# A change to a kernel

A Trainium2 kernel in Tile. Each change is traced through the code before it is run; then its result is given, and at the end why.

## The inputs

From the reference program:

~~~python
D_MODEL = 2048
BATCH = 1
SEQ = 256
DEPTH = 2
N_EVEN = (DEPTH + 1) // 2
N_ODD = DEPTH // 2
BLOCK = 128
ROPE_THETA = 10000.0
NORM_EPS = 1e-6
A_HEAD_DIM = 128
A_HEADS = D_MODEL // 2 // A_HEAD_DIM
A_WIDTH = A_HEADS * A_HEAD_DIM
A_PATTERNS = ((128, 1), (512, 4), (2048, 16))
B_WIDTH = D_MODEL // 2
B_BLOCKS = 8
B_BLOCK_DIM = B_WIDTH // B_BLOCKS
B_CONV = 4
LRU_C = 8.0
EVEN_IN = 3 * A_WIDTH + 2 * B_WIDTH
EVEN_MIX = A_WIDTH + B_WIDTH
C_HEAD_DIM = 64
C_HEADS = D_MODEL // 2 // C_HEAD_DIM
C_KV_HEADS = C_HEADS // 8
C_GROUP = C_HEADS // C_KV_HEADS
C_WIDTH = C_HEADS * C_HEAD_DIM
C_KV_WIDTH = C_KV_HEADS * C_HEAD_DIM
C_WINDOW = 128
D_WIDTH = D_MODEL // 2
D_GROUP_DIM = 16
D_GROUPS = D_WIDTH // D_GROUP_DIM
D_STATE = 64
ODD_IN = C_WIDTH + 2 * C_KV_WIDTH + D_WIDTH
ODD_MIX = C_WIDTH + D_WIDTH
D_FF = ((8 * D_MODEL // 3 + 127) // 128) * 128
FFN_CONV = 3
kernel_name = 'hybrid_dilated_lru_swa_s5_trunk'
F32 = jnp.float32
~~~

## The kernel

This version passes the check below. Parts that the changes do not touch are left out, as marked.

~~~python
import math
from contextlib import ExitStack
import numpy as np
import concourse.bass as bass
import concourse.tile as tile
from concourse import mybir
from concourse._compat import with_exitstack
F32 = mybir.dt.float32
F32R = mybir.dt.float32r
BF16 = mybir.dt.bfloat16
I32 = mybir.dt.int32
AF = mybir.ActivationFunctionType
ALU = mybir.AluOpType
PSUM = bass.MemoryType.PSUM
P = 128
D = 2048
T = 256
KT = D // P
EPS = 1e-6
NEG = -1.0e30
FLOOR = -3.0e38
DFF = 5504
FT = DFF // P
SEGS = (22, 21)
A_SCALE = 128.0 ** -0.5
C_SCALE = 64.0 ** -0.5
MAGIC = 12582912.0
# ... lines 28 to 32 left out
def split8(n):
    m = -(-n // 8)
    res, o = [], 0
    for j in range(m):
        c = n // m + (j < n % m)
        res.append((o, c))
        o += c
    return res
@with_exitstack
def trunk(ctx: ExitStack, tc: tile.TileContext, a: dict, out: bass.AP):
    nc = tc.nc
    V, S, G, PE, DMA = nc.vector, nc.scalar, nc.gpsimd, nc.tensor, nc.sync
    cst = ctx.enter_context(tc.tile_pool(name="cst", bufs=1))
    sb = ctx.enter_context(tc.tile_pool(name="sb", bufs=1))
    pp = ctx.enter_context(tc.tile_pool(name="pp", bufs=1, space=PSUM))
    uid = [0]
    def nm(s):
        uid[0] += 1
        return f"{s}_{uid[0]}"
    def t1(shape=(P, T), dtype=F32):
        return sb.tile(list(shape), dtype, tag="t1", name=nm("t1"), bufs=16)
    def t2(shape=(P, 512), dtype=F32):
        return sb.tile(list(shape), dtype, tag="t2", name=nm("t2"), bufs=48)
    def sm(shape=(P, 128), dtype=F32):
        return sb.tile(list(shape), dtype, tag="sm", name=nm("sm"), bufs=6)
    def act_tile():
        return t2((P, 2, T), F32R)
    def f32_tiles():
        t = t2((P, 2, T))
        return [t[:, 0, :], t[:, 1, :]]
    def psm():
        return pp.tile([P, 2, T], F32, tag="mm", name=nm("mm"), bufs=2)
    def pss():
        return pp.tile([P, 512], F32, tag="sp", name=nm("sp"), bufs=4)
    def psx():
        return pp.tile([P, 512], F32, tag="sx", name=nm("sx"), bufs=2)
    def const(name, shape, dtype=F32, src=None):
        t = cst.tile(list(shape), dtype, name="c_" + name)
        DMA.dma_start(t, a[name] if src is None else src)
        return t
    def mm(o, l, r, start, stop, **kw):
        PE.matmul(o, l, r, start=start, stop=stop, skip_group_check=True, **kw)
    x = [cst.tile([P, T], F32, name=f"x{i}") for i in range(KT)]
    cond = cst.tile([P, D], F32, name="cond")
    DMA.dma_start(cond, a["c"].to_broadcast([P, D]))
    ada_b = [const(f"ada_b{l}", (P, 96)) for l in range(2)]
    for i in range(KT):
        DMA.dma_start(x[i], a["xT"][:, i, :])
    norm_g = const("norm_g", (P, 5, KT))
    ident = const("ident", (P, P))
    inv = const("inv", (P, 2))
# ... lines 84 to 90 left out
    def load_positions():
        posi = t1(dtype=I32)
        DMA.dma_start(posi, a["positions"].to_broadcast([P, T]))
        return posi
    posi = load_positions()
    ones = cst.tile([P, P], F32, name="ones")
    V.memset(ones, 1.0)
    epsb = cst.tile([P, 1], F32, name="epsb")
    V.memset(epsb, EPS)
    neg1 = cst.tile([P, 1], F32, name="neg1")
# ... lines 101 to 105 left out
        V.scalar_tensor_tensor(th, th, 1.0, cs, op0=ALU.add, op1=ALU.mult)
        V.tensor_scalar_mul(cs, th, 0.5)
    mods = [cst.tile([P, 96], F32, name=f"mods{l}") for l in range(2)]
    def ada_tile(l, j):
        w = sb.tile([P, D], F32, tag="w", name=nm("ada"), bufs=3)
        DMA.dma_start(w, a["adaT"][l, j])
        V.tensor_tensor_reduce(out=w, in0=w, in1=cond, scale=1.0, scalar=0.0, op0=ALU.mult,
                               op1=ALU.add, accum_out=mods[l][:, j:j + 1])
    ada_left = []
    for l, q in ((0, 2), (0, 4), (0, 3), (0, 5), (1, 1), (1, 0), (1, 2), (1, 4), (1, 3), (1, 5)):
        ada_left += [(l, q * KT + i) for i in range(KT)]
    ada_done = [0]
    ada_quota = [0.0]
    def ada_fill(n):
        ada_quota[0] += n
        while ada_quota[0] >= 1.0 and ada_done[0] < len(ada_left):
            ada_quota[0] -= 1.0
            ada_tile(*ada_left[ada_done[0]])
            ada_done[0] += 1
    def ada_upto(n):
        while ada_done[0] < n:
            ada_tile(*ada_left[ada_done[0]])
            ada_done[0] += 1
    def bias_mods(l, q):
        m = mods[l][:, q * KT:(q + 1) * KT]
        V.tensor_tensor(m, m, ada_b[l][:, q * KT:(q + 1) * KT], op=ALU.add)
        return m
    def norm_affine(l, q, g):
        sh = bias_mods(l, q)
        sc = bias_mods(l, q + 1)
        A = cst.tile([P, KT], F32, name=nm("A"))
        V.scalar_tensor_tensor(A, sc, 1.0, norm_g[:, g, :], op0=ALU.add, op1=ALU.mult)
        return A, sh
    def rms():
        acc = t1()
        for i in range(KT):
            if i == 0:
                S.activation(acc, x[i], AF.Square)
            else:
                sq = t1()
                S.activation(sq, x[i], AF.Square)
                V.tensor_tensor(acc, acc, sq, op=ALU.add)
        ps = pss()
        mm(ps[:, :T], ones, acc, True, True)
        rt = t1()
        S.activation(rt, ps[:, :T], AF.Sqrt, bias=epsb, scale=1.0 / D)
        r = t1()
        V.reciprocal(r, rt)
        return r
    def modulated(A, sh):
        r = rms()
        return [modulated_tile(i, r, A, sh) for i in range(KT)]
    def modulated_tile(i, r, A, sh):
        t = t1()
        V.scalar_tensor_tensor(t, x[i], A[:, i:i + 1], r, op0=ALU.mult, op1=ALU.mult)
        o = act_tile()
        S.activation(o[:, 0, :], t, AF.Identity, bias=sh[:, i:i + 1])
        V.scalar_tensor_tensor(o[:, 1, :], t, sh[:, i:i + 1], o[:, 0, :].bitcast(F32),
                               op0=ALU.add, op1=ALU.subtract)
        return o
    def split_to(o, src):
        S.copy(o[:, 0, :], src)
        V.tensor_tensor(o[:, 1, :], src, o[:, 0, :].bitcast(F32), op=ALU.subtract)
    def pieces(src, n):
        w = sb.tile([P, D], F32, tag="w", name=nm("w"), bufs=3)
        DMA.dma_start(w[:, :n], src[:, :n])
        res = []
        for o in range(0, n, 1024):
            m = min(1024, n - o)
            hi = sb.tile([P, 1024], F32R, tag="hi", name=nm("hi"), bufs=4)
            lo = sb.tile([P, 1024], F32R, tag="lo", name=nm("lo"), bufs=4)
            S.copy(hi[:, :m], w[:, o:o + m])
            V.tensor_tensor(lo[:, :m], w[:, o:o + m], hi[:, :m].bitcast(F32), op=ALU.subtract)
            res.append((hi, lo))
        return res
    def group(srcs, acts):
        ps = psm()
        k, nk = 0, sum(n for _, n in srcs)
        for src, n in srcs:
            pc = pieces(src, n * 256)
            for kk in range(n):
                hi, lo = pc[kk // 4]
                xa = acts[k]
                for m in range(2):
                    c = slice((kk % 4) * 256 + m * P, (kk % 4) * 256 + m * P + P)
                    mm(ps[:, m, :], hi[:, c], xa[:, 0, :], k == 0 and m == 0, False)
                    mm(ps[:, m, :], hi[:, c], xa[:, 1, :], False, False)
                    mm(ps[:, m, :], lo[:, c], xa[:, 0, :], False, k == nk - 1)
                k += 1
        return ps
    def group_f32(src, acts):
        ps = psm()
        nk = len(acts)
        w = sb.tile([P, D], F32, tag="w", name=nm("w"), bufs=3)
        DMA.dma_start(w[:, :nk * T], src[:, :nk * T])
        for k in range(nk):
            for m in range(2):
                mm(ps[:, m, :], w[:, k * T + m * P:k * T + m * P + P], acts[k], k == 0 and m == 0, k == nk - 1)
        return ps
    def slab(src, n, xa, first, last, pv, pg):
        w = sb.tile([P, D], F32, tag="w", name=nm("w"), bufs=3)
        DMA.dma_start(w[:, :n], src)
        hl = []
        for o in range(0, n, 1024):
            c = min(1024, n - o)
            hi = sb.tile([P, 1024], F32R, tag="hi", name=nm("hi"), bufs=4)
            lo = sb.tile([P, 1024], F32R, tag="lo", name=nm("lo"), bufs=4)
            S.copy(hi[:, :c], w[:, o:o + c])
            V.tensor_tensor(lo[:, :c], w[:, o:o + c], hi[:, :c].bitcast(F32), op=ALU.subtract)
            hl.append((hi, lo))
        for i, o in enumerate(pv):
            hi, lo = hl[0]
            cs, bs = slice((i // 2) * 512, (i // 2) * 512 + 512), slice((i % 2) * P, (i % 2) * P + P)
            mm(o, xa[:, 0, bs], hi[:, cs], first, False)
            mm(o, xa[:, 1, bs], hi[:, cs], False, False)
            mm(o, xa[:, 0, bs], lo[:, cs], False, last)
        for i, o in enumerate(pg):
            c = i * T + (1024 if pv else 0)
            hi, lo = hl[c // 1024]
            for m in range(2):
                cs = slice(c % 1024 + m * P, c % 1024 + m * P + P)
                mm(o[:, m, :], hi[:, cs], xa[:, 0, :], first and m == 0, False)
                mm(o[:, m, :], hi[:, cs], xa[:, 1, :], False, False)
                mm(o[:, m, :], lo[:, cs], xa[:, 0, :], False, last)
    def out_proj(name, g0, gate, acts, quota, chunked=False):
        f32 = acts[0].dtype == F32
        sp = split8(len(acts))
        for g in range(8):
            srcs = [(a[name][g0 + g * len(sp) + i], n) for i, (_, n) in enumerate(sp)]
            ps = group_f32(srcs[0][0], acts) if f32 else group(srcs, acts)
            for m in range(2):
                i = 2 * g + m
                xi, pi = x[i], ps[:, m, :]
                if chunked:
                    xi, pi = xi.rearrange("p (c j) -> p j c", j=4), pi.rearrange("p (j c) -> p j c", j=4)
                V.scalar_tensor_tensor(xi, pi, gate[:, i:i + 1], xi, op0=ALU.mult, op1=ALU.add)
            ada_fill(quota)
        return g0 + 8 * len(sp)
    def reduce_2pi(ang, tmp):
        V.tensor_scalar(tmp, ang, 1.0 / (2 * math.pi), MAGIC, op0=ALU.mult, op1=ALU.add)
        V.tensor_scalar_sub(tmp, tmp, MAGIC)
        for c in (C1, C2, C3):
            V.scalar_tensor_tensor(ang, tmp, -c, ang, op0=ALU.mult, op1=ALU.add)
    def sin_cos1(sn, cm, ang):
        S.activation(sn, ang, AF.Sin)
        S.activation(cm, ang, AF.Sin, scale=0.5)
        V.scalar_tensor_tensor(cm, cm, -2.0, cm, op0=ALU.mult, op1=ALU.mult)
    r0 = rms()
    A0, sh0 = cst.tile([P, KT], F32, name="A0"), mods[0][:, 0:KT]
    b1 = cst.tile([P, KT], F32, name="b1")
    V.tensor_scalar_add(b1, ada_b[0][:, KT:2 * KT], 1.0)
    def banks():
        return [p.rearrange("p a t -> p (a t)") for p in (psm(), psm())] + [pss() for _ in range(4)] + [psx()]
    ada_first = [(k, q) for k in range(KT) for q in (1, 0)]
    ready = [0]
    def ada_start(n):
        while ready[0] < min(n, 2 * KT):
            k, q = ada_first[ready[0]]
            c = slice(k, k + 1)
            ada_tile(0, q * KT + k)
            if q == 1:
                V.scalar_tensor_tensor(A0[:, c], mods[0][:, KT + k:KT + k + 1], b1[:, c], norm_g[:, 0, c],
                                       op0=ALU.add, op1=ALU.mult)
            else:
                V.tensor_tensor(sh0[:, c], sh0[:, c], ada_b[0][:, c], op=ALU.add)
                h.append(modulated_tile(k, r0, A0, sh0))
            ready[0] += 1
    h = []
    slabs = (("ev_a", 1792, 4, 3), ("ev_b", 1792, 0, 7), ("ev_c", 1536, 0, 6))
    part = []
    for si, (name, n, nv, ng) in enumerate(slabs):
        p = banks()[:nv + ng]
        for k in range(8):
            ada_start(2 * k + 2 if si == 0 else 16 + (8 * (si - 1) + k + 1) * 10 // 16)
            slab(a[name][k], n, h[k], k == 0, k == 7, p[:nv], [b.rearrange("p (a t) -> p a t", a=2) for b in p[nv:]])
        for b in p:
            o = t2()
            S.copy(o, b)
            part.append(o)
    def slab_rest(si):
        name, n, nv, ng = slabs[si]
        p = banks()[:nv + ng]
        for k in range(8, KT):
            ada_start(2 * k + 2)
            slab(a[name][k], n, h[k], k == 8, k == 15, p[:nv], [b.rearrange("p (a t) -> p a t", a=2) for b in p[nv:]])
        res = part[7 * si:7 * si + nv + ng]
        for o, b in zip(res, p):
            V.tensor_tensor(o, b, o, op=ALU.add)
        return res[:nv], [o.rearrange("p (a t) -> p a t", a=2) for o in res[nv:]]
    def rope_tables(i, posi):
        ang, tmp = t1(), t1()
        V.tensor_copy(ang, posi)
        V.tensor_scalar_mul(ang, ang, inv[:, i:i + 1])
        reduce_2pi(ang, tmp)
        sn = cst.tile([P, T], F32, tag="sin", name=f"sin{i}")
        cs = cst.tile([P, T], F32, tag="cos", name=f"cos{i}")
        sin_cos1(sn, cs, ang)
        V.tensor_scalar_add(cs, cs, 1.0)
        V.tensor_scalar_mul(sn, sn, sgn[:, i:i + 1])
        return cs, sn
    def rope(o, src, tab, half):
        cs, sn = tab
        sw = t1()
        for b in range(0, P, 2 * half):
            S.copy(sw[b:b + half, :], src[b + half:b + 2 * half, :])
            S.copy(sw[b + half:b + 2 * half, :], src[b:b + half, :])
        V.tensor_tensor(sw, sw, sn, op=ALU.mult)
        V.tensor_tensor(o, src, cs, op=ALU.mult)
        V.tensor_tensor(o, o, sw, op=ALU.add)
    rope_a = rope_tables(0, posi)
    lam = lru_p[:, 7, :]
    sp2 = cst.tile([P, 8], F32, name="sp2")
    e, q, s1, s2 = (cst.tile([P, 8], F32, name=nm("sp")) for _ in range(4))
    V.tensor_scalar_mul(q, lam, -1.0)
    V.tensor_tensor(e, lam, q, op=ALU.max)
# ... lines 321 to 323 left out
    V.tensor_tensor(s1, e, s2, op=ALU.mult)
    V.tensor_tensor(s2, s1, s1, op=ALU.mult)
    V.tensor_scalar(e, s2, 1.0 / 17, 1.0 / 15, op0=ALU.mult, op1=ALU.add)
    for d in (13, 11, 9, 7, 5, 3, 1):
        V.tensor_tensor(e, e, s2, op=ALU.mult)
        V.tensor_scalar_add(e, e, 1.0 / d)
    V.tensor_tensor(e, e, s1, op=ALU.mult)
    V.tensor_scalar_max(q, q, 0.0)
    V.tensor_scalar_mul(q, q, 0.5)
    V.tensor_tensor(e, e, q, op=ALU.add)
    V.tensor_scalar_mul(sp2, e, 4.0)
    gb2 = cst.tile([P, 2, 8], F32, name="gb2")
    V.tensor_scalar_mul(gb2, lru_p[:, 5:7, :], 0.5)
    s5w = prepare_s5(nc, a, dict(s5c, t1=t1, t2=t2, sm=sm, cst=cst, reduce_2pi=reduce_2pi,
                                 sin_cos1=sin_cos1, nm=nm, ident=ident))
    dp = ctx.enter_context(tc.tile_pool(name="dp", bufs=1, space=bass.MemoryType.DRAM))
    s5d = [[dp.tile([P, 512], F32, name=f"s5_{i}_{j}") for j in range(6)] for i in range(8)]
    for i in range(8):
        DMA.dma_start(s5d[i][5], s5_turn(nc, s5w, i))
    def scores(ps, q, k):
        mm(ps[:, 0:P], q[:, 0:P], k[:, 0:P], True, True)
        mm(ps[:, P:384], q[:, P:T], k[:, 0:T], True, True)
    def masked_max(s, mx, ps, mask):
        for b, c in ((0, slice(0, P)), (1, slice(P, 384))):
            V.tensor_tensor_reduce(out=s[:, c], in0=ps[:, c], in1=mask[:, c], scale=1.0, scalar=FLOOR,
                                   op0=ALU.add, op1=ALU.max, accum_out=mx[:, b:b + 1])
    def weights_T(s, rd):
        for b, c in ((0, slice(0, P)), (1, slice(P, 384))):
            V.tensor_scalar_mul(s[:, c], s[:, c], rd[:, b:b + 1])
        tp = pss()
        for j in range(3):
            PE.transpose(tp[:, j * P:(j + 1) * P], s[:, j * P:(j + 1) * P], ident)
        pt = t2((P, 384))
        S.copy(pt, tp[:, :384])
        return pt
    def attend(o, pt, v0, v1):
        mm(o[:, 0:P], v0, pt[:, 0:P], True, True)
        mm(o[:, P:T], v0, pt[:, P:T], True, False)
        mm(o[:, P:T], v1, pt[:, T:384], False, True)
    def attn_a1(q, k):
        ps = pss()
        scores(ps, q, k)
        s = t2((P, 384))
        st = sm((P, 8))
        masked_max(s, st[:, 0:2], ps, mask_a)
        V.tensor_scalar_mul(st[:, 2:4], st[:, 0:2], -A_SCALE)
        for b, c in ((0, slice(0, P)), (1, slice(P, 384))):
            S.activation(s[:, c], s[:, c], AF.Exp, bias=st[:, 2 + b:3 + b], scale=A_SCALE)
            V.tensor_tensor_reduce(out=s[:, c], in0=s[:, c], in1=mult_a[:, c], scale=1.0, scalar=0.0,
# ... lines 373 to 375 left out
    def attn_a2(h, s, rd, v, o):
        pt = weights_T(s, rd)
        po = pss()
        attend(po, pt, *(v[2 * (h // 4) + b][:, (h % 4) * P:(h % 4 + 1) * P] for b in range(2)))
        S.copy(o, po[:, :T])
    def roped(src):
        r = []
        for m in range(2):
            o = t1()
            rope(o, src[:, m, :], rope_a, 64)
            r.append(o)
        return r
    mix = []
    def heads(j, q, k):
        q, k = roped(q), roped(k)
        mix.extend(f32_tiles())
        w = [attn_a1(q[m], k[m]) for m in range(2)]
        for m in range(2):
            attn_a2(2 * j + m, *w[m], v, mix[2 * j + m])
    def lru1(i, x2, xin):
        bx, tt, aa = x2
# ... lines 397 to 402 left out
        DMA.dma_start(gw, a["gates"][i])
        pgt = psx()
        mm(pgt[:, 0:T], gw[:, 0, :], xc, True, True)
        mm(pgt[:, T:2 * T], gw[:, 1, :], xc, True, True)
        th, ti, r1 = t1(), t1(), t1()
        S.activation(th, pgt[:, 0:T], AF.Tanh, bias=gb2[:, 0, i:i + 1], scale=0.5)
        S.activation(tt, th, AF.Tanh, bias=sp2[:, i:i + 1], scale=sp2[:, i:i + 1])
        S.activation(ti, pgt[:, T:2 * T], AF.Tanh, bias=gb2[:, 1, i:i + 1], scale=0.5)
        V.scalar_tensor_tensor(bx, ti, 1.0, xc, op0=ALU.add, op1=ALU.mult)
        S.activation(r1, tt, AF.Identity, bias=1.0)
        V.reciprocal(r1, r1)
        V.tensor_tensor(bx, bx, r1, op=ALU.mult)
# ... lines 415 to 417 left out
    _, (k1, q2, k2, q3, k3, yb0, xb0) = slab_rest(1)
# ... lines 419 to 421 left out
    _, (yb1, xb1, yb2, xb2, yb3, xb3) = slab_rest(2)
    for half, ys, xs in ((0, (yb0, yb1), (xb0, xb1)), (1, (yb2, yb3), (xb2, xb3))):
# ... lines 424 to 429 left out
        for g in range(2):
            S.activation(ys[g], ys[g], AF.Gelu_apprx_tanh)
        for g in range(2):
            mix += f32_tiles()
            V.tensor_tensor(bx[g], bx[g], tt[g], op=ALU.mult)
            for m in range(2):
                hs = t1()
                V.tensor_tensor_scan(hs, aa[g][:, m, :], bx[g][:, m, :], 0.0, op0=ALU.mult, op1=ALU.add)
                V.tensor_tensor(mix[8 + 4 * half + 2 * g + m], hs, ys[g][:, m, :], op=ALU.mult)
        ada_fill(8)
    ada_upto(16)
    gate = bias_mods(0, 2)
    g0 = out_proj("ev_out", 0, gate, mix[:8], 1.4)
    out_proj("ev_out", g0, gate, mix[8:], 1.4)
    def ffn(l, h, quota, gate_of, each):
        fp = cst.tile([P, 4, 2 * FT], F32, tag="ffn_p", name=f"ffn_p{l}")
        DMA.dma_start(fp, a[f"ffn_p{l}"])
        m0, g0, gate = 0, 0, None
        for seg in SEGS:
            gated = [act_tile() for _ in range(seg)]
            for m in range(m0, m0 + seg):
                ps = group([(a[f"ffn_in{l}"][2 * m + i], 8) for i in range(2)], h)
                cv = []
                for s in range(2):
                    c = t1()
                    j = s * FT + m
                    S.activation(c, ps[:, s, :], AF.Identity, bias=fp[:, 3, j:j + 1], scale=fp[:, 2, j:j + 1])
                    for d in (1, 2):
                        V.scalar_tensor_tensor(c[:, d:], ps[:, s, :T - d], fp[:, 2 - d, j:j + 1], c[:, d:],
                                               op0=ALU.mult, op1=ALU.add)
                    cv.append(c)
                S.activation(cv[0], cv[0], AF.Gelu_apprx_tanh)
                V.tensor_tensor(cv[0], cv[0], cv[1], op=ALU.mult)
                split_to(gated[m - m0], cv[0])
                ada_fill(quota)
                each(m)
            if gate is None:
                gate = gate_of()
            g0 = out_proj(f"ffn_out{l}", g0, gate, gated, quota)
            m0 += seg
    ada_upto(48)
    A, sh = norm_affine(0, 3, 1)
    h = modulated(A, sh)
    def gate0():
        ada_upto(64)
        return bias_mods(0, 5)
    def each(m):
        if m % 5 == 2 and m // 5 < 8:
            for d, t in zip(s5d[m // 5][:5], s5_tables(nc, s5w, m // 5, psx, mm)):
                DMA.dma_start(d, t)
    ffn(0, h, 0.95, gate0, each)
    ada_upto(96)
    A, sh = norm_affine(1, 0, 2)
    h = modulated(A, sh)
    sinks = cst.tile([P, 16], F32, name="sinks")
    DMA.dma_start(sinks, a["sinks"].to_broadcast([P, 16]))
    glb2 = const("glb", (P, 8))
    V.tensor_scalar_mul(glb2, glb2, 0.5)
    rope_c = rope_tables(1, load_positions())
    def od_group(g):
        return group([(a["od_in"][2 * g + i], 8) for i in range(2)], h)
    zs = []
    def s5(i):
        if i % 2 == 0:
            zs.extend(f32_tiles())
        tabs = [t2() for _ in range(6)]
        for d, t in zip(s5d[i], tabs):
            DMA.dma_start(t, d)
        s5_tile(nc, s5w, i, us[i], tabs, zs[i], psx, mm)
    mix = []
    ps = od_group(4)
    ks = t1()
    rope(ks, ps[:, 0, :], rope_c, 32)
    vT = t1()
    S.copy(vT, ps[:, 1, :])
    tp = pss()
    vt = []
    for b in range(2):
        PE.transpose(tp[:, b * P:(b + 1) * P], vT[:, b * P:(b + 1) * P], ident)
        o = t1()[:, :P]
        S.copy(o, tp[:, b * P:(b + 1) * P])
        vt.append(o)
    kd = []
    for j in range(2):
        k2 = t1()
        for b in range(2):
            S.copy(k2[b * 64:(b + 1) * 64, :], ks[j * 64:(j + 1) * 64, :])
        kd.append(k2)
    def attn_c1(hd, q):
        r = slice((hd % 2) * 64, (hd % 2) * 64 + 64)
        ps = pss()
        scores(ps, q[r], kd[hd // 8][r])
        s = t2((P, 384))
# ... lines 523 to 526 left out
        V.tensor_scalar_mul(st[:, 4:6], st[:, 2:4], -1.0)
        for b, c in ((0, slice(0, P)), (1, slice(P, 384))):
            S.activation(s[:, c], s[:, c], AF.Exp, bias=st[:, 4 + b:5 + b], scale=C_SCALE,
                         accum_out=st[:, 6 + b:7 + b])
        S.activation(st[:, 8:10], st[:, 4:6], AF.Exp, bias=sk)
        V.tensor_tensor(st[:, 6:8], st[:, 6:8], st[:, 8:10], op=ALU.add)
        V.reciprocal(st[:, 10:12], st[:, 6:8])
        return s, st[:, 10:12]
    def attn_c2(hd, s, rd, po):
        pt = weights_T(s, rd)
        vs = slice((hd // 8) * 64, (hd // 8) * 64 + 64)
        attend(po[(hd % 2) * 64:(hd % 2) * 64 + 64], pt, vt[0][:, vs], vt[1][:, vs])
    for g in range(4):
        ps = od_group(g)
        mix += f32_tiles()
        q = []
        for m in range(2):
            q.append(t1())
            rope(q[m], ps[:, m, :], rope_c, 32)
        w = {e: attn_c1(4 * g + e, q[e // 2]) for e in range(2)}
        for m in range(2):
            po = pss()
            for e in (2 * m, 2 * m + 1):
                if e + 2 < 4:
                    w[e + 2] = attn_c1(4 * g + e + 2, q[(e + 2) // 2])
                attn_c2(4 * g + e, *w[e], po)
            S.copy(mix[2 * g + m], po[:, :T])
        ada_fill(2.0)
    us = [t2((P, 2, 4, 64)) for _ in range(4)]
    us = [us[i // 2][:, i % 2] for i in range(8)]
    for g in range(4):
        ps = od_group(5 + g)
        for m in range(2):
            s5_load(nc, us[2 * g + m], ps[:, m, :])
            s5(2 * g + m)
        ada_fill(2.0)
    ada_upto(112)
    gate = bias_mods(1, 2)
    g0 = out_proj("od_out", 0, gate, mix[:8], 1.4)
    for i in range(8):
        S.activation(zs[i], zs[i], AF.Gelu_apprx_tanh)
    for g in range(4):
        ps = group_f32(a["glu"][g], zs)
        mix += f32_tiles()
        for m in range(2):
            i = 2 * g + m
            th = t1()
            S.activation(th, ps[:, m, :], AF.Tanh, bias=glb2[:, i:i + 1], scale=0.5)
            V.scalar_tensor_tensor(th, th, 1.0, zs[i], op0=ALU.add, op1=ALU.mult)
            S.activation(mix[8 + i], th, AF.Copy, scale=0.5)
    out_proj("od_out", g0, gate, mix[8:], 1.4, chunked=True)
    ada_upto(144)
    A, sh = norm_affine(1, 3, 3)
    h = modulated(A, sh)
    def gate1():
        ada_upto(160)
        return bias_mods(1, 5)
    ffn(1, h, 1.6, gate1, lambda m: None)
    r = rms()
    for i in range(KT):
        o = t1()
        V.scalar_tensor_tensor(o, x[i], norm_g[:, 4, i:i + 1], r, op0=ALU.mult, op1=ALU.mult)
        DMA.dma_start(out[:, i, :], o)
def cmul(V, o_re, o_im, ar, ai, br, bi, tmp):
    V.tensor_tensor(tmp, ai, bi, op=ALU.mult)
    V.tensor_tensor(o_re, ar, br, op=ALU.mult)
    V.tensor_tensor(o_re, o_re, tmp, op=ALU.subtract)
    V.tensor_tensor(tmp, ai, br, op=ALU.mult)
    V.tensor_tensor(o_im, ar, bi, op=ALU.mult)
    V.tensor_tensor(o_im, o_im, tmp, op=ALU.add)
def prepare_s5(nc, a, f):
    V, S = nc.vector, nc.scalar
    cst, sm = f["cst"], f["sm"]
    st = f["st"]
    lre, lim = st[:, 0, :], st[:, 1, :]
    new = lambda: sm((P, 32))
    src, dt, tmp, ti = st[:, 2, :], new(), new(), sm((P, 32), I32)
    V.tensor_scalar(tmp, src, 1.0 / math.log(2.0), MAGIC, op0=ALU.mult, op1=ALU.add)
    V.tensor_scalar_sub(tmp, tmp, MAGIC)
    V.tensor_scalar(tmp, tmp, -127.0, 128.0, op0=ALU.max, op1=ALU.min)
    V.scalar_tensor_tensor(dt, tmp, -LN2_HI, src, op0=ALU.mult, op1=ALU.add)
    V.scalar_tensor_tensor(dt, tmp, -LN2_LO, dt, op0=ALU.mult, op1=ALU.add)
    V.tensor_scalar(dt, dt, -1.0, 1.0, op0=ALU.max, op1=ALU.min)
    V.tensor_scalar(tmp, tmp, 127.0, 8388608.0, op0=ALU.add, op1=ALU.mult)
    V.tensor_copy(ti, tmp)
# ... lines 612 to 614 left out
    V.tensor_tensor(dt, dt, tmp, op=ALU.mult)
    V.tensor_scalar(dt, dt, 2.0, 1.0, op0=ALU.mult, op1=ALU.add)
    V.tensor_tensor(dt, dt, ti.bitcast(F32), op=ALU.mult)
    ak = cst.tile([P, 2, 4, 32], F32, name="s5_ak")
    a_re, a_im = ak[:, 0, 0, :], ak[:, 1, 0, :]
    em, ang, sn, cm = new(), new(), new(), new()
    V.tensor_tensor(em, lre, dt, op=ALU.mult)
    V.tensor_tensor(ang, lim, dt, op=ALU.mult)
# ... lines 623 to 625 left out
    V.scalar_tensor_tensor(em, em, 2.0, tmp, op0=ALU.mult, op1=ALU.mult)
    f["reduce_2pi"](ang, tmp)
    f["sin_cos1"](sn, cm, ang)
    r4 = cst.tile([P, 32], F32, name="s5_r4")
    phi = cst.tile([P, 32], F32, name="s5_phi")
    V.tensor_scalar_add(r4, em, 1.0)
    V.tensor_tensor(r4, r4, r4, op=ALU.mult)
    V.tensor_tensor(r4, r4, r4, op=ALU.mult)
    V.tensor_scalar_mul(phi, ang, 4.0)
    f["reduce_2pi"](phi, tmp)
    V.tensor_tensor(a_re, em, cm, op=ALU.mult)
    V.tensor_tensor(a_re, a_re, em, op=ALU.add)
    V.tensor_tensor(cm, a_re, cm, op=ALU.add)
    V.tensor_scalar_add(a_re, cm, 1.0)
    V.scalar_tensor_tensor(a_im, em, 1.0, sn, op0=ALU.add, op1=ALU.mult)
    fr, fi = dt, em
    V.tensor_tensor(tmp, lre, lre, op=ALU.mult)
    V.tensor_tensor(sn, lim, lim, op=ALU.mult)
    V.tensor_tensor(tmp, tmp, sn, op=ALU.add)
    V.reciprocal(tmp, tmp)
    V.tensor_tensor(fr, cm, lre, op=ALU.mult)
    V.tensor_tensor(sn, a_im, lim, op=ALU.mult)
    V.tensor_tensor(fr, fr, sn, op=ALU.add)
    V.tensor_tensor(fr, fr, tmp, op=ALU.mult)
    V.tensor_tensor(fi, a_im, lre, op=ALU.mult)
    V.tensor_tensor(sn, cm, lim, op=ALU.mult)
    V.tensor_tensor(fi, fi, sn, op=ALU.subtract)
    V.tensor_tensor(fi, fi, tmp, op=ALU.mult)
    fb = cst.tile([P, 2, 32], F32, name="s5_f")
# ... lines 655 to 661 left out
def s5_tables(nc, w, i, pss, mm):
    V, S, G, PE = nc.vector, nc.scalar, nc.gpsimd, nc.tensor
    t1, t2, sm, a, par, ident = (w[k] for k in ("t1", "t2", "sm", "a", "par", "ident"))
    ts = slice(4 * i, 4 * i + 4)
    def powers(k0, k1, x):
        n = k1 - k0 + 1
        s = [P, 4, n, 16]
        d = [t1((P, 4, 4, 16)) for _ in range(3)]
        ar, ai = (w["ak"][:, r, k0 - 1:k1, ts].rearrange("p k t -> p t k").unsqueeze(3).to_broadcast(s) for r in (0, 1))
        xr, xi = (v.unsqueeze(2).to_broadcast(s) for v in x)
        o = slice(4 - n, 4)
        cmul(V, d[0][:, :, o, :], d[1][:, :, o, :], ar, ai, xr, xi, d[2][:, :, o, :])
        return d
    craw = t1((P, 4, 4, 16))
    nc.sync.dma_start(craw, a["s5_cb"][i])
    d = powers(1, 4, (craw[:, 0], craw[:, 1]))
    c0 = t1((P, 2, 4, 2, 16))
    ckf = [t2() for _ in range(2)]
    ck = [v.rearrange("p (t k e c) -> p t k e c", t=4, k=4, e=2) for v in ckf]
    for r in range(2):
        for e in range(2):
            m = par[:, 1 + r, e:e + 1]
            S.activation(ck[r][:, :, :, e, :], d[r], AF.Copy, scale=m)
            S.activation(c0[:, r, :, e, :], craw[:, r], AF.Copy, scale=m)
    b0, tmp = [sm((P, 4, 16)) for _ in range(2)], sm((P, 4, 16))
    fr, fi = (w["f"][:, r, ts].unsqueeze(2).to_broadcast([P, 4, 16]) for r in (0, 1))
    cmul(V, b0[0], b0[1], fr, fi, craw[:, 2], craw[:, 3], tmp)
    d = powers(1, 3, b0)
    bT = [t2() for _ in range(2)]
    bk = []
    for r in range(2):
        S.copy(d[r][:, :, 0, :], b0[r])
        o = t2((P, 4, 4, 2, 16))
        for e in range(2):
            S.activation(o[:, :, :, e, :], d[r], AF.Copy, scale=par[:, 1, e:e + 1])
        tp = pss()
        for t in range(4):
            PE.transpose(tp[:, t * P:(t + 1) * P], o[:, t].rearrange("p k e c -> p (k e c)"), ident)
        S.copy(bT[r], tp)
        bk.append(o)
    dd = sm((P, 4, 32))
    V.tensor_tensor(dd, w["eye"].unsqueeze(1).to_broadcast([P, 4, 32]),
                    w["d"][:, ts].unsqueeze(2).to_broadcast([P, 4, 32]), op=ALU.mult)
    kps = pss().rearrange("p (t c) -> p t c", t=4)
    for t in range(4):
        mm(kps[:, t, 0:32], ident, dd[:, t, :], True, False)
        for r in range(2):
            mm(kps[:, t, 0:32], bk[r][:, t].rearrange("p k e c -> p (k e c)"),
               c0[:, r, t].rearrange("p e c -> p (e c)"), False, r == 1)
    kTf = t2()
    kT = kTf.rearrange("p (t j c) -> p t j c", t=4, j=4)
    G.memset(kTf, 0.0)
    for k in range(4):
        for q in range(k, 4):
            S.copy(kT[32 * q:32 * q + 32, :, k + 3 - q, :], kps[32 * k:32 * k + 32, :, 0:32])
    return *bT, *ckf, kTf
def s5_turn(nc, w, i):
    V, t1 = nc.vector, w["t1"]
    ts = slice(4 * i, 4 * i + 4)
    ang, tmp = t1((P, 4, 64)), t1((P, 4, 64))
    V.tensor_tensor(ang, w["phi"][:, ts].unsqueeze(2).to_broadcast([P, 4, 64]),
                    w["cnt"][:, 0, :].unsqueeze(1).to_broadcast([P, 4, 64]), op=ALU.mult)
    w["reduce_2pi"](ang, tmp)
    rotf = w["t2"]()
    rot = rotf.rearrange("p (r t c) -> p r t c", r=2, t=4)
    w["sin_cos1"](rot[:, 1], rot[:, 0], ang)
    V.tensor_scalar_add(rot[:, 0], rot[:, 0], 1.0)
    return rotf
def s5_load(nc, u, ups):
    un = ups.rearrange("p (c j) -> p j c", j=4)
    for t in range(4):
        for q in range(4):
            nc.scalar.copy(u[32 * q:32 * q + 32, t, :], un[32 * t:32 * t + 32, 3 - q, :])
def s5_tile(nc, w, i, u, tabs, z, pss, mm):
    V, S, G = nc.vector, nc.scalar, nc.gpsimd
    t1 = w["t1"]
    bT, ck = ([v.rearrange("p (t s) -> p t s", t=4) for v in tabs[j:j + 2]] for j in (0, 2))
    kT = tabs[4].rearrange("p (t s) -> p t s", t=4)
    rot = tabs[5].rearrange("p (r t c) -> p r t c", r=2, t=4)
    new = lambda: t1((P, 4, 64))
    dec = new()
    for t in range(4):
        S.activation(dec[:, t, :], w["cnt"][:, 1, :], AF.Copy, scale=w["r4"][:, 4 * i + t:4 * i + t + 1])
    vps = pss().rearrange("p (r t c) -> p r t c", r=2, t=4)
    for r in range(2):
        for t in range(4):
            mm(vps[:, r, t, :], bT[r][:, t, :], u[:, t, :], True, True)
    vr, vi = vps[:, 0], vps[:, 1]
    cs, sn = rot[:, 0], rot[:, 1]
    wr, wi, x1, x2 = new(), new(), new(), new()
    V.tensor_tensor(wr, vr, cs, op=ALU.mult)
    V.tensor_tensor(x1, vi, sn, op=ALU.mult)
    V.tensor_tensor(wr, wr, x1, op=ALU.add)
    V.tensor_tensor(wi, vi, cs, op=ALU.mult)
    V.tensor_tensor(x2, vr, sn, op=ALU.mult)
    V.tensor_tensor(wi, wi, x2, op=ALU.subtract)
    fl = lambda t: t.rearrange("p t c -> p (t c)")
    V.tensor_tensor_scan(fl(x1), fl(dec), fl(wr), 0.0, op0=ALU.mult, op1=ALU.add)
    V.tensor_tensor_scan(fl(x2), fl(dec), fl(wi), 0.0, op0=ALU.mult, op1=ALU.add)
    hs = w["t2"]((P, 2, 4, 64))
    V.memset(hs[:, :, :, 0:1], 0.0)
    n = 63
    V.tensor_tensor(wr[:, :, :n], x1[:, :, :n], cs[:, :, :n], op=ALU.mult)
    V.tensor_tensor(wi[:, :, :n], x2[:, :, :n], sn[:, :, :n], op=ALU.mult)
    V.tensor_tensor(hs[:, 0, :, 1:], wr[:, :, :n], wi[:, :, :n], op=ALU.subtract)
    V.tensor_tensor(x1[:, :, :n], x1[:, :, :n], sn[:, :, :n], op=ALU.mult)
    V.tensor_tensor(x2[:, :, :n], x2[:, :, :n], cs[:, :, :n], op=ALU.mult)
    V.tensor_tensor(hs[:, 1, :, 1:], x1[:, :, :n], x2[:, :, :n], op=ALU.add)
    yps = pss()[:, :T].rearrange("p (t c) -> p t c", t=4)
    for t in range(4):
        mm(yps[:, t, :], kT[:, t, :], u[:, t, :], True, False)
        for r in range(2):
            mm(yps[:, t, :], ck[r][:, t, :], hs[:, r, t, :], False, r == 1)
    z = z.rearrange("p (j c) -> p j c", j=4)
    for t in range(4):
        for j in range(4):
            S.copy(z[32 * t:32 * t + 32, j, :], yps[32 * j:32 * j + 32, t, :])
def _chunks(w, cols, ks):
    res = []
    for c in cols:
        for k0, n in ks:
            t = w[k0 * P:(k0 + n) * P, c].reshape(n, P, -1).transpose(1, 0, 2).reshape(P, -1)
            if t.shape[1] < 2048:
                t = np.concatenate([t, np.zeros((P, 2048 - t.shape[1]), t.dtype)], axis=1)
            res.append(t)
    return np.ascontiguousarray(np.stack(res))
def _run(n, step, off=0):
    return [slice(off + i * step, off + (i + 1) * step) for i in range(n)]
def _columns(v):
    return np.ascontiguousarray(v.reshape(-1, P).T)
def _layout(i):
    i = {k: np.asarray(v) for k, v in i.items()}
    r = {}
    r["c"] = i["c"].reshape(1, D)
    r["positions"] = i["positions"].reshape(1, T)
    r["xT"] = i["x"][0].T.reshape(KT, P, T).transpose(1, 0, 2)
    r["adaT"] = i["ada_w"].transpose(0, 2, 1).reshape(2, 96, P, D)
    r["norm_g"] = np.stack([_columns(v) for v in (i["norm_mix"][0], i["norm_ffn"][0], i["norm_mix"][1],
                                                  i["norm_ffn"][1], i["norm_final"])], axis=1)
    halves = [(0, 8), (8, 8)]
    w = i["ev_w_in"][0]
    q, k = _run(4, 256), _run(4, 256, 1024)
    xb, yb = _run(4, 256, 3072), _run(4, 256, 4096)
    for name, cols in (("ev_a", (slice(2048, 3072), q[0], k[0], q[1])),
                       ("ev_b", (k[1], q[2], k[2], q[3], k[3], yb[0], xb[0])),
                       ("ev_c", (yb[1], xb[1], yb[2], xb[2], yb[3], xb[3]))):
        r[name] = np.concatenate([w[:, c] for c in cols], axis=1).reshape(KT, P, -1)
    w = i["ev_w_out"][0]
    r["ev_out"] = np.concatenate([_chunks(w, _run(8, 256), [h]) for h in halves])
    w = i["od_w_in"][0]
    r["od_in"] = _chunks(w, _run(9, 256), halves)
    r["glu"] = _chunks(i["od_glu_w"][0], _run(4, 256), [(0, 8)])
    w = i["od_w_out"][0]
    r["od_out"] = np.concatenate([_chunks(w, _run(8, 256), [h]) for h in halves])
    for l in range(2):
        r[f"ada_b{l}"] = _columns(i["ada_b"][l])
        w = i["ffn_w_in"][l]
        cols = [np.r_[m * P:(m + 1) * P, DFF + m * P:DFF + (m + 1) * P] for m in range(FT)]
        r[f"ffn_in{l}"] = _chunks(w, cols, halves)
        w = i["ffn_w_out"][l]
        parts, k0 = [], 0
        for s in SEGS:
            parts.append(_chunks(w, _run(8, 256), [(k0 + o, n) for o, n in split8(s)]))
            k0 += s
        r[f"ffn_out{l}"] = np.concatenate(parts)
        r[f"ffn_p{l}"] = np.stack([_columns(v) for v in (*i["ffn_conv_w"][l], i["ffn_conv_b"][l])], axis=1)
    r["lru_p"] = np.stack([_columns(v) for v in (*i["ev_conv_w"][0], i["ev_conv_b"][0], i["ev_gate_a_b"][0],
                                                 i["ev_gate_x_b"][0], i["ev_lambda"][0])], axis=1)
    r["gates"] = np.stack([i["ev_gate_a_w"][0], i["ev_gate_x_w"][0]], axis=2)
    r["sinks"] = i["od_sinks"].reshape(1, 16)
    r["glb"] = _columns(i["od_glu_b"][0])
    def states(v):
        return v.reshape(32, P).T
    ld = np.repeat(i["od_log_dt"][0][:, None], 64, axis=1)
    r["s5_st"] = np.stack([states(v) for v in (i["od_a_re"][0], i["od_a_im"][0], ld)], axis=1)
    bc = [v.transpose(0, 2, 1) for v in (i["od_c_re"][0], i["od_c_im"][0])] + [i["od_b_re"][0], i["od_b_im"][0]]
    r["s5_cb"] = np.stack(bc).reshape(4, 8, 4, P, 16).transpose(1, 3, 0, 2, 4)
    r["s5_d"] = np.tile(i["od_d"][0].reshape(32, 32).T, (4, 1))
    row = np.arange(P)
# ... lines 841 to 847 left out
    r["inv"] = np.stack([np.tile(inv[0], 2), np.tile(inv[1], 4)], axis=1).astype(f32)
    r["sgn"] = np.stack([np.where(row % (2 * n) < n, -1.0, 1.0) for n in (64, 32)], axis=1).astype(f32)
    t, s = np.arange(T)[:, None], np.arange(T)[None, :]
    d = t - s
    times = ((d >= 0) & (d <= 128)).astype(f32) + ((d >= 0) & (d % 4 == 0)) + ((d >= 0) & (d % 16 == 0))
    near = (d >= 0) & (d <= 127)
    bf = mybir.dt.np(BF16) if hasattr(mybir.dt, "np") else __import__("ml_dtypes").bfloat16
    pack = lambda m: np.concatenate([m[:P, :P], m[P:, :]], axis=1)
    r["mult_a"] = pack(times).astype(bf)
    r["mask_a"] = pack(np.where(times > 0, 0.0, NEG)).astype(bf)
    r["mask_c"] = pack(np.where(near, 0.0, NEG)).astype(bf)
    return {k: np.ascontiguousarray(v) for k, v in r.items()}
def kernel(**inputs):
    import concourse.bacc as bacc
# ... lines 862 to 864 left out
    aps = {k: nc.dram_tensor("in_" + k, v.shape, mybir.dt.from_np(v.dtype), kind="ExternalInput").ap()
           for k, v in arrays.items()}
    o = nc.dram_tensor("out_x", (P, KT, T), F32, kind="ExternalOutput").ap()
# ... lines 868 to 870 left out
    got = r.results[0]["out_x"]
    return np.ascontiguousarray(got.transpose(1, 0, 2).reshape(D, T).T)[None]
~~~

## The check

Each version is built for the chip and then run in the instruction-level simulator with its race detector on. The run must end, and the outputs must be finite and agree with the reference within bounds. A version can fail by a data race, a semaphore race, a deadlock, NaN or inf, wrong values, a read of memory that it has not written, or a refusal by the build. The simulator fills memory that was never written with NaN and refuses most reads of bytes that still belong to an earlier tile. Tile gives a tile its slot at its first write; tiles of one tag take their slots in the order in which the code first writes them, while other ready work may be reordered; a deadlock over slots is found when the kernel is built.

## Change 1, to the kernel above

~~~diff
--- before.py
+++ after.py
@@ -112,8 +112,8 @@
         V.tensor_tensor_reduce(out=w, in0=w, in1=cond, scale=1.0, scalar=0.0, op0=ALU.mult,
                                op1=ALU.add, accum_out=mods[l][:, j:j + 1])
     ada_left = []
-    for l, q in ((0, 2), (0, 4), (0, 3), (0, 5), (1, 1), (1, 0), (1, 2), (1, 4), (1, 3), (1, 5)):
-        ada_left += [(l, q * KT + i) for i in range(KT)]
+    for l, qs in ((0, (1, 0)), (0, (2,)), (0, (4, 3)), (0, (5,)), (1, (1, 0)), (1, (2,)), (1, (4, 3)), (1, (5,))):
+        ada_left += [(l, q * KT + i) for i in range(KT) for q in qs]
     ada_done = [0]
     ada_quota = [0.0]
     def ada_fill(n):
@@ -130,12 +130,6 @@
         m = mods[l][:, q * KT:(q + 1) * KT]
         V.tensor_tensor(m, m, ada_b[l][:, q * KT:(q + 1) * KT], op=ALU.add)
         return m
-    def norm_affine(l, q, g):
-        sh = bias_mods(l, q)
-        sc = bias_mods(l, q + 1)
-        A = cst.tile([P, KT], F32, name=nm("A"))
-        V.scalar_tensor_tensor(A, sc, 1.0, norm_g[:, g, :], op0=ALU.add, op1=ALU.mult)
-        return A, sh
     def rms():
         acc = t1()
         for i in range(KT):
@@ -152,9 +146,6 @@
         r = t1()
         V.reciprocal(r, rt)
         return r
-    def modulated(A, sh):
-        r = rms()
-        return [modulated_tile(i, r, A, sh) for i in range(KT)]
     def modulated_tile(i, r, A, sh):
         t = t1()
         V.scalar_tensor_tensor(t, x[i], A[:, i:i + 1], r, op0=ALU.mult, op1=ALU.mult)
@@ -163,6 +154,19 @@
         V.scalar_tensor_tensor(o[:, 1, :], t, sh[:, i:i + 1], o[:, 0, :].bitcast(F32),
                                op0=ALU.add, op1=ALU.subtract)
         return o
+    def modulator(l, q, g):
+        r = rms()
+        A, b1 = cst.tile([P, KT], F32, tag="A", name=nm("A")), cst.tile([P, KT], F32, tag="b1", name=nm("b1"))
+        V.tensor_scalar_add(b1, ada_b[l][:, (q + 1) * KT:(q + 2) * KT], 1.0)
+        at = ada_left.index((l, (q + 1) * KT))
+        sc, sh, b0 = mods[l][:, (q + 1) * KT:], mods[l][:, q * KT:], ada_b[l][:, q * KT:]
+        def tile_of(i):
+            ada_upto(at + 2 * i + 2)
+            c = slice(i, i + 1)
+            V.scalar_tensor_tensor(A[:, c], sc[:, c], b1[:, c], norm_g[:, g, c], op0=ALU.add, op1=ALU.mult)
+            V.tensor_tensor(sh[:, c], sh[:, c], b0[:, c], op=ALU.add)
+            return modulated_tile(i, r, A, sh)
+        return tile_of
     def split_to(o, src):
         S.copy(o[:, 0, :], src)
         V.tensor_tensor(o[:, 1, :], src, o[:, 0, :].bitcast(F32), op=ALU.subtract)
@@ -250,34 +254,30 @@
         S.activation(sn, ang, AF.Sin)
         S.activation(cm, ang, AF.Sin, scale=0.5)
         V.scalar_tensor_tensor(cm, cm, -2.0, cm, op0=ALU.mult, op1=ALU.mult)
-    r0 = rms()
-    A0, sh0 = cst.tile([P, KT], F32, name="A0"), mods[0][:, 0:KT]
-    b1 = cst.tile([P, KT], F32, name="b1")
-    V.tensor_scalar_add(b1, ada_b[0][:, KT:2 * KT], 1.0)
     def banks():
         return [p.rearrange("p a t -> p (a t)") for p in (psm(), psm())] + [pss() for _ in range(4)] + [psx()]
-    ada_first = [(k, q) for k in range(KT) for q in (1, 0)]
-    ready = [0]
-    def ada_start(n):
-        while ready[0] < min(n, 2 * KT):
-            k, q = ada_first[ready[0]]
-            c = slice(k, k + 1)
-            ada_tile(0, q * KT + k)
-            if q == 1:
-                V.scalar_tensor_tensor(A0[:, c], mods[0][:, KT + k:KT + k + 1], b1[:, c], norm_g[:, 0, c],
-                                       op0=ALU.add, op1=ALU.mult)
-            else:
-                V.tensor_tensor(sh0[:, c], sh0[:, c], ada_b[0][:, c], op=ALU.add)
-                h.append(modulated_tile(k, r0, A0, sh0))
-            ready[0] += 1
+    def pairs(p):
+        return [b.rearrange("p (a t) -> p a t", a=2) for b in p]
+    def slab_start(name, l, q, g, quota):
+        tile_of = modulator(l, q, g)
+        p, h = pairs(banks()), []
+        for k in range(KT):
+            h.append(tile_of(k))
+            slab(a[name][k], 1792, h[k], k == 0, k == KT - 1, (), p)
+            ada_fill(quota)
+        return h, p
+    tile_of = modulator(0, 0, 0)
     h = []
     slabs = (("ev_a", 1792, 4, 3), ("ev_b", 1792, 0, 7), ("ev_c", 1536, 0, 6))
     part = []
     for si, (name, n, nv, ng) in enumerate(slabs):
         p = banks()[:nv + ng]
         for k in range(8):
-            ada_start(2 * k + 2 if si == 0 else 16 + (8 * (si - 1) + k + 1) * 10 // 16)
-            slab(a[name][k], n, h[k], k == 0, k == 7, p[:nv], [b.rearrange("p (a t) -> p a t", a=2) for b in p[nv:]])
+            if si == 0:
+                h.append(tile_of(k))
+            else:
+                ada_fill(10.0 / 16)
+            slab(a[name][k], n, h[k], k == 0, k == 7, p[:nv], pairs(p[nv:]))
         for b in p:
             o = t2()
             S.copy(o, b)
@@ -286,12 +286,15 @@
         name, n, nv, ng = slabs[si]
         p = banks()[:nv + ng]
         for k in range(8, KT):
-            ada_start(2 * k + 2)
-            slab(a[name][k], n, h[k], k == 8, k == 15, p[:nv], [b.rearrange("p (a t) -> p a t", a=2) for b in p[nv:]])
+            if si == 0:
+                h.append(tile_of(k))
+            else:
+                ada_fill(0.7)
+            slab(a[name][k], n, h[k], k == 8, k == 15, p[:nv], pairs(p[nv:]))
         res = part[7 * si:7 * si + nv + ng]
         for o, b in zip(res, p):
             V.tensor_tensor(o, b, o, op=ALU.add)
-        return res[:nv], [o.rearrange("p (a t) -> p a t", a=2) for o in res[nv:]]
+        return res[:nv], pairs(res[nv:])
     def rope_tables(i, posi):
         ang, tmp = t1(), t1()
         V.tensor_copy(ang, posi)
@@ -436,19 +439,19 @@
                 hs = t1()
                 V.tensor_tensor_scan(hs, aa[g][:, m, :], bx[g][:, m, :], 0.0, op0=ALU.mult, op1=ALU.add)
                 V.tensor_tensor(mix[8 + 4 * half + 2 * g + m], hs, ys[g][:, m, :], op=ALU.mult)
-        ada_fill(8)
-    ada_upto(16)
+    ada_upto(48)
     gate = bias_mods(0, 2)
-    g0 = out_proj("ev_out", 0, gate, mix[:8], 1.4)
-    out_proj("ev_out", g0, gate, mix[8:], 1.4)
-    def ffn(l, h, quota, gate_of, each):
+    g0 = out_proj("ev_out", 0, gate, mix[:8], 1.2)
+    out_proj("ev_out", g0, gate, mix[8:], 1.2)
+    def ffn(l, quota, gate_of, each):
         fp = cst.tile([P, 4, 2 * FT], F32, tag="ffn_p", name=f"ffn_p{l}")
         DMA.dma_start(fp, a[f"ffn_p{l}"])
         m0, g0, gate = 0, 0, None
+        h, first = slab_start(f"ffn_first{l}", l, 3, 2 * l + 1, 0.4 * quota)
         for seg in SEGS:
             gated = [act_tile() for _ in range(seg)]
             for m in range(m0, m0 + seg):
-                ps = group([(a[f"ffn_in{l}"][2 * m + i], 8) for i in range(2)], h)
+                ps = first[m] if m < 7 else group([(a[f"ffn_in{l}"][2 * (m - 7) + i], 8) for i in range(2)], h)
                 cv = []
                 for s in range(2):
                     c = t1()
@@ -461,33 +464,28 @@
                 S.activation(cv[0], cv[0], AF.Gelu_apprx_tanh)
                 V.tensor_tensor(cv[0], cv[0], cv[1], op=ALU.mult)
                 split_to(gated[m - m0], cv[0])
-                ada_fill(quota)
+                ada_fill(quota if m >= 7 else 0)
                 each(m)
             if gate is None:
                 gate = gate_of()
             g0 = out_proj(f"ffn_out{l}", g0, gate, gated, quota)
             m0 += seg
-    ada_upto(48)
-    A, sh = norm_affine(0, 3, 1)
-    h = modulated(A, sh)
     def gate0():
-        ada_upto(64)
+        ada_upto(96)
         return bias_mods(0, 5)
     def each(m):
-        if m % 5 == 2 and m // 5 < 8:
-            for d, t in zip(s5d[m // 5][:5], s5_tables(nc, s5w, m // 5, psx, mm)):
+        if m % 4 == 0 and 2 <= m // 4 < 10:
+            for d, t in zip(s5d[m // 4 - 2][:5], s5_tables(nc, s5w, m // 4 - 2, psx, mm)):
                 DMA.dma_start(d, t)
-    ffn(0, h, 0.95, gate0, each)
-    ada_upto(96)
-    A, sh = norm_affine(1, 0, 2)
-    h = modulated(A, sh)
+    ffn(0, 1.1, gate0, each)
+    h, first = slab_start("od_first", 1, 0, 2, 0.5)
     sinks = cst.tile([P, 16], F32, name="sinks")
     DMA.dma_start(sinks, a["sinks"].to_broadcast([P, 16]))
     glb2 = const("glb", (P, 8))
     V.tensor_scalar_mul(glb2, glb2, 0.5)
     rope_c = rope_tables(1, load_positions())
     def od_group(g):
-        return group([(a["od_in"][2 * g + i], 8) for i in range(2)], h)
+        return first[g] if g < 7 else group([(a["od_in"][2 * (g - 7) + i], 8) for i in range(2)], h)
     zs = []
     def s5(i):
         if i % 2 == 0:
@@ -497,7 +495,7 @@
             DMA.dma_start(t, d)
         s5_tile(nc, s5w, i, us[i], tabs, zs[i], psx, mm)
     mix = []
-    ps = od_group(4)
+    ps = od_group(0)
     ks = t1()
     rope(ks, ps[:, 0, :], rope_c, 32)
     vT = t1()
@@ -537,7 +535,7 @@
         vs = slice((hd // 8) * 64, (hd // 8) * 64 + 64)
         attend(po[(hd % 2) * 64:(hd % 2) * 64 + 64], pt, vt[0][:, vs], vt[1][:, vs])
     for g in range(4):
-        ps = od_group(g)
+        ps = od_group(1 + g)
         mix += f32_tiles()
         q = []
         for m in range(2):
@@ -560,9 +558,9 @@
             s5_load(nc, us[2 * g + m], ps[:, m, :])
             s5(2 * g + m)
         ada_fill(2.0)
-    ada_upto(112)
+    ada_upto(144)
     gate = bias_mods(1, 2)
-    g0 = out_proj("od_out", 0, gate, mix[:8], 1.4)
+    g0 = out_proj("od_out", 0, gate, mix[:8], 1.2)
     for i in range(8):
         S.activation(zs[i], zs[i], AF.Gelu_apprx_tanh)
     for g in range(4):
@@ -575,13 +573,10 @@
             V.scalar_tensor_tensor(th, th, 1.0, zs[i], op0=ALU.add, op1=ALU.mult)
             S.activation(mix[8 + i], th, AF.Copy, scale=0.5)
     out_proj("od_out", g0, gate, mix[8:], 1.4, chunked=True)
-    ada_upto(144)
-    A, sh = norm_affine(1, 3, 3)
-    h = modulated(A, sh)
     def gate1():
-        ada_upto(160)
+        ada_upto(192)
         return bias_mods(1, 5)
-    ffn(1, h, 1.6, gate1, lambda m: None)
+    ffn(1, 1.6, gate1, lambda m: None)
     r = rms()
     for i in range(KT):
         o = t1()
@@ -785,6 +780,8 @@
                 t = np.concatenate([t, np.zeros((P, 2048 - t.shape[1]), t.dtype)], axis=1)
             res.append(t)
     return np.ascontiguousarray(np.stack(res))
+def _rows(w, cols):
+    return np.ascontiguousarray(np.concatenate([w[:, c] for c in cols], axis=1).reshape(-1, P, sum(w[:1, c].size for c in cols)))
 def _run(n, step, off=0):
     return [slice(off + i * step, off + (i + 1) * step) for i in range(n)]
 def _columns(v):
@@ -805,11 +802,13 @@
     for name, cols in (("ev_a", (slice(2048, 3072), q[0], k[0], q[1])),
                        ("ev_b", (k[1], q[2], k[2], q[3], k[3], yb[0], xb[0])),
                        ("ev_c", (yb[1], xb[1], yb[2], xb[2], yb[3], xb[3]))):
-        r[name] = np.concatenate([w[:, c] for c in cols], axis=1).reshape(KT, P, -1)
+        r[name] = _rows(w, cols)
     w = i["ev_w_out"][0]
     r["ev_out"] = np.concatenate([_chunks(w, _run(8, 256), [h]) for h in halves])
     w = i["od_w_in"][0]
-    r["od_in"] = _chunks(w, _run(9, 256), halves)
+    cols = [_run(9, 256)[g] for g in (4, 0, 1, 2, 3, 5, 6, 7, 8)]
+    r["od_first"] = _rows(w, cols[:7])
+    r["od_in"] = _chunks(w, cols[7:], halves)
     r["glu"] = _chunks(i["od_glu_w"][0], _run(4, 256), [(0, 8)])
     w = i["od_w_out"][0]
     r["od_out"] = np.concatenate([_chunks(w, _run(8, 256), [h]) for h in halves])
@@ -817,7 +816,8 @@
         r[f"ada_b{l}"] = _columns(i["ada_b"][l])
         w = i["ffn_w_in"][l]
         cols = [np.r_[m * P:(m + 1) * P, DFF + m * P:DFF + (m + 1) * P] for m in range(FT)]
-        r[f"ffn_in{l}"] = _chunks(w, cols, halves)
+        r[f"ffn_first{l}"] = _rows(w, cols[:7])
+        r[f"ffn_in{l}"] = _chunks(w, cols[7:], halves)
         w = i["ffn_w_out"][l]
         parts, k0 = [], 0
         for s in SEGS:
~~~

### Trace

1. Hunks in order.
- `ada_left` is rebuilt: interleaved, and now includes (0, q=1/0), 192 entries in all.
- `norm_affine` and `modulated` go. `modulator` comes in, with `cst` tags "A" and "b1" (one slot each), `ada_upto(at + 2*i + 2)`, and bias per column.
- `ada_start` and its state go. `pairs` and `slab_start` come in; `slab_start` takes all of `banks()`: 2 `mm`, 4 `sp`, 1 `sx`.
- The first slabs use `tile_of` and `ada_fill`.
- The even tail has new counts: `ada_upto(48)`, quota 1.2.
- `ffn` obtains `h, first` from `slab_start`; groups m < 7 come from `first`, and the rest index `ffn_in` by m - 7.
- `each` shifts to m = 8, 12, ..., 36.
- The odd layer calls `slab_start("od_first", ...)`, and `od_group(g)` returns `first[g]` for g < 7, in a new group order.
- Host side: `_rows`, `od_first`, `ffn_first{l}`, and shortened `od_in` and `ffn_in`.

2. Indices of `ada_left`. (0,(1,0)) fills 0..31, (0,2) 32..47, (0,(4,3)) 48..79, (0,5) 80..95, (1,(1,0)) 96..127, (1,2) 128..143, (1,(4,3)) 144..175, (1,5) 176..191. The gates call `ada_upto(48)`, 96, 144 and 192, each the end of its group. `at` for (0,0) is index of (0,16) = 0; for (0,3) it is (0,64) = 48; for (1,0) 96; for (1,3) 144. Tile i needs entries at+2i (scale) and at+2i+1 (shift), and `ada_upto(at + 2 * i + 2)` covers both, for i = 0, 7 and 15 alike. Every column of `mods` is written before its read.

3. Is the affine arithmetic right? `b1` is the bias of q+1 plus 1, so `A[:, c]` = (sc + b1) * norm_g, and `sh` gets its bias once per column. The rows are g = 0, 1, 2 and 3 for the four calls (2*l+1 gives 1 and 3), matching the removed calls. The gate columns q = 2 and 5 are biased once, by `bias_mods`. Values agree.

4. Do the one-slot tags "A" and "b1" block? All accesses to an earlier `A` are in `modulated_tile` calls, complete by k = 15 of that call's loop, and the next `modulator` comes later in the code. The first one ends in `slab_rest(0)`, whose call sits in a left-out line, but `v` is used well before the first `ffn`. No line makes an old `A` reader need the new `A`.

5. Host shapes. `np.r_` columns and slices both give `w[:1, c].size` = 256, so 7 groups give 1792, the width that `slab` is given. `reshape(-1, P, 1792)` gives 16 chunks. In `slab` with `pv = ()`, group i = 6 starts at column 1536, so `hl[1]` at 512..767 of its 768 valid columns. `od_in` keeps 2 column groups, 4 chunks, and `od_group(7)`, `(8)` read 0..3. `ffn_in` keeps 36, and m = 42 reads 70 and 71 of 72. All within bounds. The new odd order (4, 0, 1, 2, 3, 5, ...) makes `od_group(0)` the K/V group, 1..4 the queries and 5..8 the S5 input, as the callers expect.

6. PSUM accumulation in `slab_start`. Each of the 7 tiles is one 2 KiB bank. `first and m == 0` puts one start in each bank, at k = 0; the m = 1 half then finds its bits clear and overwrites. That is how the Trainium skill's PSUM page describes the `first_mm` zero region and the clear-bit rule.

7. PSUM slots in `ffn`. `modulator` runs `rms()`, whose `pss()` is read by the Sqrt activation before the banks are taken. The loop of 16 then uses only SBUF besides the seven banks. For m = 0..6 the body reads `first[m]` with S and V, with no new PSUM tile. At m = 7, `group` takes `psm()`, whose two slots held `first[0]` and `first[1]`, already read. `each` takes `psx` from m = 8 on, after `first[6]` is read at m = 6. `ffn` closes.

8. SBUF slots in `ffn`. Tag t2 has 48: `h` 16, `gated` 22, and the tables need 2 + 2 + 2 + 1 = 7, so 45. Fits.

9. PSUM slots in the odd layer. `slab_start("od_first", 1, 0, 2, 0.5)` returns with `first[0]`, `first[1]` in the two `mm` slots, `first[2]` to `first[5]` in all four `sp` slots (`bufs=4`), and `first[6]` in one of two `sx` slots. Next, `ps = od_group(0)` reads `first[0]`. Then `tp = pss()` with `PE.transpose(tp[:, b * P:(b + 1) * P], vT...)` wants a fifth `sp` slot. Who frees one, and can that reader run before `tp` is written?

10. The readers of `first[2]` are in the query loop at g = 1: `rope(q[m], ps[:, m, :], rope_c, 32)`. Inside, `S.copy(sw[...], src[...])` first writes `sw = t1()`, and `V.tensor_tensor(o, src, cs, ...)` first writes `q[m] = t1()`. Both tiles have tag t1 and stand later in the code than `o = t1()[:, :P]`, `S.copy(o, tp[...])`. Tiles of one tag are first written in code order, so `sw` and `q` of g = 1 must follow the `vt` tiles, which read `tp`. The chain: `tp` waits for `first[2]`'s slot; that slot waits for the rope at g = 1; the rope's t1 tiles follow `vt`; `vt` needs `tp`. That is a cycle.

11. Could another `sp` holder leave earlier? `first[3]` and `first[4]` are read by the same rope at g = 2 and 3, into still later t1 tiles. `first[5]` is read at `od_group(5)` by `s5_load`, which writes `us`, of tag t2. The t2 tiles before it include `s = t2((P, 384))` in `attn_c1` and `pt`, written from data in `pss()` tiles (`scores`, `tp` in `weights_T`) that come after the stuck `tp` in tag sp. `us` cannot be first written ahead of them. No holder can leave.

12. Did `tp` have room before? There, `od_group(4)` came from `group`, using only `psm()`, so the four `sp` slots were free. The parking of `first[2..5]` is what the change adds. In `ffn` the same parking is harmless because no `pss()` comes before m = 7.

13. Weighing. Indices, layouts, accumulation and the `ffn` slots close. The odd layer's K/V transpose asks for a fifth tile of a four-slot PSUM tag while all four hold projections whose readers queue behind it through tags t1 and t2. This holds on every schedule, and slot deadlocks are found at the build, before any simulation. The forecast is a deadlock.

Verdict before the run: it deadlocks (chance of passing: 3 in 100).

### Result

The version deadlocked.

~~~text
DeadlockException: Deadlock detected!
Tile sp_1974_14411 (needed by I-14412, InstMatmult from kernel.py::506) is waiting for a slot of tag 'sp' of pool 'pp' (bufs=4); all of that tag's slots are held by sp_1843_13404, sp_1844_13405, sp_1845_13406, sp_1846_13407.
Tile mm_2203_15628 (needed by I-15639, InstMatmult from kernel.py::74) is waiting for a slot of tag 'mm' of pool 'pp' (bufs=2); all of that tag's slots are held by mm_1842_13403, mm_2161_15322.
Tile ada_2254_16007 (needed by I-16008, InstDMACopy from kernel.py::111) is waiting for a slot of tag 'w' of pool 'sb' (bufs=3); all of that tag's slots are held by w_2246_15936, w_2249_15960, w_2253_15987.
If the tiles on a line above must be live at the same time, raise bufs= for their tag or give some of them another tag.
  line 868, in kernel: with tile.TileContext(nc) as tc:
~~~

## Why change 1 failed

Another version passed the same check. Against the failing version (the hunks that bear on the fault; one other is left out):

~~~diff
--- before.py
+++ after.py
@@ -254,16 +254,17 @@
         S.activation(sn, ang, AF.Sin)
         S.activation(cm, ang, AF.Sin, scale=0.5)
         V.scalar_tensor_tensor(cm, cm, -2.0, cm, op0=ALU.mult, op1=ALU.mult)
-    def banks():
-        return [p.rearrange("p a t -> p (a t)") for p in (psm(), psm())] + [pss() for _ in range(4)] + [psx()]
+    def banks(n=7):
+        res = [p.rearrange("p a t -> p (a t)") for p in (psm(), psm())]
+        return res + [psx()] + [pss() for _ in range(n - 3)]
     def pairs(p):
         return [b.rearrange("p (a t) -> p a t", a=2) for b in p]
-    def slab_start(name, l, q, g, quota):
+    def slab_start(name, l, q, g, n, quota):
         tile_of = modulator(l, q, g)
-        p, h = pairs(banks()), []
+        p, h = pairs(banks(n)), []
         for k in range(KT):
             h.append(tile_of(k))
-            slab(a[name][k], 1792, h[k], k == 0, k == KT - 1, (), p)
+            slab(a[name][k], n * T, h[k], k == 0, k == KT - 1, (), p)
             ada_fill(quota)
         return h, p
     tile_of = modulator(0, 0, 0)
@@ -478,14 +479,14 @@
             for d, t in zip(s5d[m // 4 - 2][:5], s5_tables(nc, s5w, m // 4 - 2, psx, mm)):
                 DMA.dma_start(d, t)
     ffn(0, 1.1, gate0, each)
-    h, first = slab_start("od_first", 1, 0, 2, 0.5)
+    h, first = slab_start("od_first", 1, 0, 2, 3, 0.2)
     sinks = cst.tile([P, 16], F32, name="sinks")
     DMA.dma_start(sinks, a["sinks"].to_broadcast([P, 16]))
     glb2 = const("glb", (P, 8))
     V.tensor_scalar_mul(glb2, glb2, 0.5)
     rope_c = rope_tables(1, load_positions())
     def od_group(g):
-        return first[g] if g < 7 else group([(a["od_in"][2 * (g - 7) + i], 8) for i in range(2)], h)
+        return first[g] if g < 3 else group([(a["od_in"][2 * (g - 3) + i], 8) for i in range(2)], h)
     zs = []
     def s5(i):
         if i % 2 == 0:
@@ -807,8 +808,8 @@
     r["ev_out"] = np.concatenate([_chunks(w, _run(8, 256), [h]) for h in halves])
     w = i["od_w_in"][0]
     cols = [_run(9, 256)[g] for g in (4, 0, 1, 2, 3, 5, 6, 7, 8)]
-    r["od_first"] = _rows(w, cols[:7])
-    r["od_in"] = _chunks(w, cols[7:], halves)
+    r["od_first"] = _rows(w, cols[:3])
+    r["od_in"] = _chunks(w, cols[3:], halves)
     r["glu"] = _chunks(i["od_glu_w"][0], _run(4, 256), [(0, 8)])
     w = i["od_w_out"][0]
     r["od_out"] = np.concatenate([_chunks(w, _run(8, 256), [h]) for h in halves])
~~~

`slab_start("od_first", 1, 0, 2, 0.5)` parks seven odd projections in PSUM: `first[0]`, `first[1]` in tag `mm`, `first[2]` to `first[5]` in all four `sp` slots, `first[6]` in `sx`. The K/V code then writes `tp = pss()` by `PE.transpose`, a fifth `sp` tile. The message shows it: `sp_1974_14411` waits while four consecutively named tiles, `sp_1843_13404` to `sp_1846_13407`, hold the tag; likely they are `first[2]` to `first[5]`.

Their readers stand later. `first[2]` is read by the query `rope` into t1 tiles that the code first writes after the `vt` tiles, which need `tp`; `first[5]` is read by `s5_load`, after the attention has taken more `sp` tiles. The deciding rule, first writes of one tag keep code order, is the check's. `mm_1842_13403`, likely `first[1]`, is still held as well. The `ada` line is likely the weight stream backed up behind.

The repair parks three projections only, and `banks(3)` yields two `psm()`, one `psx()` and no `pss()`, so `sp` is empty when `tp` comes. `od_group` and the `od_first`/`od_in` split follow with 3. This cures the cycle. In the passing kernel before the change, `od_group(4)` used `group`, hence only `psm()`.

On a chip. The build stops while the instructions are being ordered, so no program exists and nothing reaches a chip.

The trace in hindsight. The forecast was right. Steps 9 and 10 decided it: four `sp` slots held by parked projections, a fifth asked for by the K/V transpose, and the t1 chain back to `tp`; step 11 excludes the other holders. The message confirms tag and `bufs=4`, and its waiting matmul is the transpose by position.

Step 4 is false in "All accesses to an earlier `A` are in `modulated_tile` calls": `tile_of` itself writes `A` and reads `b1`. Those accesses stand in the same loop, so its conclusion holds. Step 8's count of 45 holds: its 7 is two `ckf`, two `bT`, two `o` and `kTf` in `s5_tables`.

The result settles the odd-layer doubt; the passing version likely keeps seven banks in `ffn` (its call there is not among the printed hunks), which would bear out step 7.

To carry over. When a change keeps accumulators in every slot of a PSUM tag past their loop, find the next tile of that tag in code order and check that at least one holder's reader can run before it, following the first-write order of the tags the readers write.
